# A change to a kernel

A Trainium2 kernel in raw Bass. Each change is traced through the code before it is run; then its result is given, and at the end why.

## The inputs

From the reference program:

~~~python
D_MODEL = 2048
BATCH = 1
SEQ = 256
DEPTH = 1
HEAD_DIM = 128
NSA_HEADS = 8
NSA_KV_HEADS = 2
NSA_GROUP = NSA_HEADS // NSA_KV_HEADS
CMP_BLOCK = 32
CMP_STRIDE = 16
SEL_BLOCK = 64
N_SEL = 16
WINDOW = 512
SEL_QUERY_BLOCK = 64
FORCE_BONUS = 1e4
DSA_HEADS = 8
KV_LATENT = 256
IDX_HEADS = 4
IDX_DIM = 64
DSA_TOPK_MAX = 256
QUERY_BLOCK = 128
GMLP_GROUPS = 8
GMLP_GROUP_DIM = 128
GMLP_WIDTH = GMLP_GROUPS * GMLP_GROUP_DIM
GMLP_CHUNK = 128
N_BRANCHES = 3
BRANCH_WIDTH = D_MODEL // 2
KV_COLS = NSA_KV_HEADS * HEAD_DIM
IN_SPLITS = (NSA_HEADS * HEAD_DIM,
             KV_COLS, KV_COLS,
             KV_COLS, KV_COLS,
             KV_COLS, KV_COLS,
             NSA_HEADS * 3,
             DSA_HEADS * HEAD_DIM,
             KV_LATENT,
             IDX_HEADS * IDX_DIM,
             IDX_DIM,
             IDX_HEADS,
             2 * GMLP_WIDTH,
             N_BRANCHES * D_MODEL)
IN_COLS = sum(IN_SPLITS)
N_GROUPS = 4
EXPERTS_PER_GROUP = 4
~~~

The reference program's inputs, by name, type and shape:

~~~text
x: float32 [1, 256, 2048]
w_in: float32 [1, 2048, 12380]
cmp_w1: float32 [1, 2, 4096, 128]
cmp_w2: float32 [1, 2, 128, 128]
cmp_pe: float32 [1, 2, 32, 128]
w_uk: float32 [1, 8, 256, 128]
w_uv: float32 [1, 8, 256, 128]
kv_norm_g: float32 [1, 256]
gmlp_ln_g: float32 [1, 1024]
gmlp_ln_b: float32 [1, 1024]
gmlp_w_s: float32 [1, 8, 128, 128]
gmlp_b_s: float32 [1, 8, 128]
w_branch: float32 [1, 3, 1024, 2048]
w_out: float32 [1, 2048, 2048]
ln1_g: float32 [1, 2048]
ln1_b: float32 [1, 2048]
router_group_w: float32 [1, 2048, 4]
router_group_b: float32 [1, 4]
router_expert_w: float32 [1, 2048, 16]
router_expert_b: float32 [1, 16]
expert_w_gate: float32 [1, 16, 2048, 512]
expert_w_up: float32 [1, 16, 2048, 512]
expert_w_down: float32 [1, 16, 512, 2048]
ln2_g: float32 [1, 2048]
ln2_b: float32 [1, 2048]
~~~

## The kernel

This version passes the check below. Parts that the changes do not touch are left out, as marked.

~~~python
from contextlib import ExitStack, contextmanager
import numpy as np
import concourse.bass as bass
from concourse import mybir
F32, F32R, I32 = mybir.dt.float32, mybir.dt.float32r, mybir.dt.int32
ALU, ACT, AX = mybir.AluOpType, mybir.ActivationFunctionType, mybir.AxisListType
P = 128
D = 2048
S = 256
T = S // P
KT = D // P
HEADS, KV, HD = 8, 2, 128
GROUP = HEADS // KV
CMP, STRIDE = 32, 16
NC = (S - CMP) // STRIDE + 1
LAT = 256
IH, ID = 4, 64
# ... lines 18 to 20 left out
NB = 3
NG, EG = 4, 4
NE = NG * EG
DE = 512
SLOTS = 64
# ... lines 26 to 35 stand in the diff
NEG = -1e30
TAKEN = -3e38
C_QA, C_KC, C_KS, C_KW, C_GN = 0, 1024, 1536, 2048, 2560
C_QB, C_CKV, C_QI, C_KI, C_UV, C_GM = 2584, 3608, 3864, 4120, 4188, 6236
CW, CG = 16, 32
# ... lines 41 to 44 left out
UNIT = 2048
RAW, SPLIT = 6, 2
QUADS = KT // 4
class Chain:
# ... lines 49 to 55 left out
    def loop(self, count, per):
# ... lines 57 to 63 left out
def build(nc, A, out):
    offset = [1152]
    made = {}
    def at(name, off, shape, dt=F32):
        return nc.alloc_sbuf_tensor_at(name, shape, dt, offset=off)
# ... lines 69 to 73 left out
        made[name] = off
        return at(name, off, shape, dt)
    with ExitStack() as ctx:
        def sem(name):
            return ctx.enter_context(nc.semaphore(name))
        w_in = A["w_in"][0]
        units = []
        def chunk_units(c0):
            for q in range(QUADS):
                src = w_in[q * 512:(q + 1) * 512, c0:c0 + 512].rearrange("(k p) n -> p k n", p=P)
# ... lines 84 to 105 left out
        UB = QUADS + 2
        BR = [2, 0, 1]
        U1 = U0 + NB * 4 * UB
# ... lines 109 to 112 left out
        raw = sb("raw", [P, RAW, UNIT])
# ... lines 114 to 116 left out
        xlo = sb("xlo", [P, KT, S], F32R)
        acc = sb("acc", [P, T, D])
# ... lines 119 to 122 left out
        qaT, qbT = qall[:, 0:HEADS, :], qall[:, HEADS:, :]
        ksT, kwx = sb("ksT", [P, KV, S]), sb("kwx", [P, KV, CW + S])
        vs, vw = sb("vs", [P, T, KV * HD]), sb("vw", [P, T, KV * HD])
        ident = sb("ident", [P, P])
# ... lines 127 to 131 left out
        qst = sb("qst", [P, 2, S])
# ... lines 133 to 135 left out
        khT = sb("khT", [P, 2, S])
# ... lines 137 to 146 left out
        rstd, ssq = sb("rstd", [P, T]), sb("ssq", [P, T])
        l2r = sb("l2r", [P, 512])
        R, O1, O2 = made["acc"], made["o1"], made["o2"]
# ... lines 150 to 173 left out
        rel = at("rel", made["pT"] + 4096, [P, 2, 3 * P])
        top8 = at("top8", made["qst"], [P, T, 8])
        sgn = at("sgn", made["qst"] + 64, [P, T, NGN])
# ... lines 177 to 183 stand in the diff
        xg = at("xg", made["qaT"], [P, KT, 2 * SLOTS])
        yhi, ylo = at("yhi", made["qbT"], [P, 2, 512], F32R), at("ylo", made["qbT"] + 4096, [P, 2, 512], F32R)
# ... lines 186 to 213 stand in the diff
            small[which] += -(-int(np.prod(shape[1:])) * 4 // 32) * 32
            return at(name, off, shape, dt)
        hh, hT = carve(0, "hh", [P, DE]), carve(0, "hT", [P, DE // P, 2 * SLOTS])
        dg = at("dg", made["ksT"], [P, T, P])
        hot, cmb = carve(0, "hot", [P, T, 2 * SLOTS]), carve(0, "cmb", [P, T, 2 * SLOTS])
        bw = at("bw", made["ksT"], [P, KT, NG + NE])
        wsl, lgT = carve(0, "wsl", [P, S], F32R), carve(0, "lgT", [P, S])
        assert small[0] <= made["ksT"] + 8192
        before, ones = carve(1, "before", [P, P]), carve(1, "ones", [P, P])
# ... lines 223 to 226 left out
        top1, top2 = (carve(1, n, [P, T, 1 + NG]) for n in ("top1", "top2"))
        ahead, rank = carve(1, "ahead", [P, T * (1 + NG), 4, 7]), carve(1, "rank", [P, T, NG + NE])
        eg, ed4 = carve(1, "eg", [P, T, NG]), carve(1, "ed4", [P, T, NG])
        ed, gp, wt1, wt2 = (carve(1, n, [P, T]) for n in ("ed", "gp", "wt1", "wt2"))
        sel, comb, pos = (carve(1, n, [P, T, NE]) for n in ("sel", "comb", "pos"))
        cnt, runs = carve(1, "cnt", [P, PASSES]), carve(1, "runs", [P, 4], I32)
        warm, tot = carve(1, "warm", [P, 4]), carve(1, "tot", [P, T, NE])
# ... lines 234 to 239 stand in the diff
        assert small[1] <= made["pT"] + 8192
        main = [ctx.enter_context(nc.psum_tensor(f"main{j}", [P, 2, 512], F32)) for j in range(2)]
        att = ctx.enter_context(nc.psum_tensor("att", [P, 4, 512], F32))
        def sems(names):
            return (sem(n) for n in names.split())
        landed = [sem(f"landed{j}") for j in range(RAW)]
        hi_done, lo_done, unit_used = sems("hi_done lo_done unit_used")
        chunk_out, u1_out = sem("chunk_out"), sem("u1_out")
        step_free = sem("step_free")
        pch, ach, dch = sems("pch ach dch")
        x_in = [sem(f"x_in{q}") for q in range(QUADS)]
        x_ps, x_hi, x_lo, consts, part_hi, part_lo = sems("x_ps x_hi x_lo consts part_hi part_lo")
        part_in = [sem(f"part_in{k}") for k in range(4)]
        gn_in, pe_in, pe_ps, pe_out, early_in, late_in = sems("gn_in pe_in pe_ps pe_out early_in late_in")
        ki_ps, ki_out, ix_ps, ix_sum, ix_mask = sems("ki_ps ki_out ix_ps ix_sum ix_mask")
        c_ssq, c_var, c_std, c_norm, c_ps, c_out = sems("c_ssq c_var c_std c_norm c_ps c_out")
        xp_sum, xp_ps, cs_out, g1_ps, g1_out, cc_ps, cc_out = sems("xp_sum xp_ps cs_out g1_ps g1_out cc_ps cc_out")
        w1_in = [sem(f"w1_in{j}") for j in range(2)]
        ws_ps, ws_out, ws_ok, gsig = sems("ws_ps ws_out ws_ok gsig")
        v_var, v_std, v_nrm, v_ok, mix_ps, mix_u, oc_hi = sems("v_var v_std v_nrm v_ok mix_ps mix_u oc_hi")
        q_st, s_ps, s_max, s_exp, s_scaled = sems("q_st s_ps s_max s_exp s_scaled")
        p_ps, p_out, o_ps, o_hi, att_free = sems("p_ps p_out o_ps o_hi att_free")
# ... lines 262 to 269 stand in the diff
            "moe_const pair_done sel_ok eg_in eg_out ed_in ed_out pos_ps np_ok")
        shared = [(U1 + 10 + j - 6) % RAW if 6 <= j < 6 + RAW else None for j in range(len(places))]
        mlanded = [sem(f"mlanded{j}") if shared[j] is None else landed[shared[j]] for j in range(len(places))]
        mbase = [0 if i is None else 16 * sum(1 for u in range(1, U1 + 4 * QUADS) if u % RAW == i) for i in shared]
        m_used, hot_ok, cmb_ok, xg_ps, xg_out, ws_t, wsl_out = sems("m_used hot_ok cmb_ok xg_ps xg_out ws_t wsl_out")
        silu_ok, h_ok, ht_ps, ht_out, y_ps, y_out, sc_ps, sc_free, y_hi, y_lo = sems("silu_ok h_ok ht_ps ht_out y_ps y_out sc_ps sc_free y_hi y_lo")
        l2_in, l2_var, l2_std, centred, out_ok, out_done = sems(
# ... lines 277 to 364 stand in the diff
        def y_of(d):
            return att[:, d, 0:pieces[d][2]] if d < 4 else main[0][:, 0, 0:pieces[d][2]]
        def scattered(n):
            return main[1][:, n % 2, :] if n < 6 else att[:, n - 4, :]
        def norm_bank(z):
            return att[:, z - 1, :] if z else main[0][:, 1, :]
        def keep_warm(pe, n, to=att[:, 3, 0:P]):
            for _ in range(n):
                pe.matmul(to, ident[:], ident[:], start=True, stop=True, skip_group_check=True)
        def moe_pe(pe, residual_T, route):
            bank = main[(NCH + 2) % 2][:, 0, :]
            lt = bank[:, 0:T * 32].rearrange("p (t n) -> p t n", t=T)[:, :, 0:NG + NE]
            pe.wait_ge(lt_out, 1)
# ... lines 378 to 390 left out
            for t in range(T):
# ... lines 392 to 395 left out
                ins.then_inc(r_ps, 1)
# ... lines 397 to 399 left out
            r_ = main[1][:, 0, :]
            flat = sel[:].rearrange("p t e -> p (t e)")
            pe.matmul(r_[:, 0:T * NE], before[:], flat, start=True, stop=False, skip_group_check=True)
            pe.matmul(r_[:, NE:T * NE], ones[:], sel[:, 0, :], start=False, stop=True,
# ... lines 404 to 414 stand in the diff
                pe.wait_ge(y_lo, before * 4 + c + 1)
                for t in range(T):
                    n = 2 * c + t
                    if n >= 2:
                        pe.wait_ge(sc_free, before * 8 + n)
                    rows, o = wsl[:, t * P:(t + 1) * P], scattered(n)
                    pe.matmul(o, rows, yhi[:, c % 2, :], start=True, stop=False)
                    pe.matmul(o, rows, ylo[:, c % 2, :], start=False, stop=True).then_inc(sc_ps, 1)
            def last_scatter(d, m):
# ... lines 424 to 427 left out
                for t in range(T):
                    n = 2 * d + t
                    pe.wait_ge(sc_free, m * 8 + n)
                    pe.matmul(main[1][:, n % 2, 0:w], wsl[:, t * P:(t + 1) * P].bitcast(F32), ysb[:, c0:c0 + w],
# ... lines 432 to 456 stand in the diff
                        scatter(c, m - 1)
                pe.wait_ge(hot_ok, 1 + m)
                put(0)
                gather(0)
                put(1)
                gather(1)
# ... lines 463 to 469 stand in the diff
                pe.wait_ge(cmb_ok, 1 + m)
                pe.wait_ge(sc_free, 1 if fixed == 0 else m * 8 - 1)
                for t in range(T):
                    pe.transpose(main[1][:, 1, t * P:(t + 1) * P], hot[:, t, :], ident[:])
                for t in range(T):
# ... lines 475 to 488 stand in the diff
                    def bias(z):
                        row = ident[:, z // 2 * 32:z // 2 * 32 + 1].to_broadcast([P, P])
                        pe.matmul(norm_bank(z), row, l2r[:], start=True, stop=False, skip_group_check=True)
                    pe.wait_ge(ht_out, 2 + m * 2)
                    for d, (c, c0, w) in enumerate(pieces):
# ... lines 494 to 506 stand in the diff
                                                stop=(f == DE // P - 1), skip_group_check=True)
                        ins.then_inc(y_ps, 1)
# ... lines 509 to 515 left out
                    for z in range(Z):
                        t, cols = blocks[z]
                        pe.wait_ge(centred, centre_order.index(z) + 1)
                        pe.matmul(norm_bank(z), dg[:, t, :], out_acc[:, t, cols], start=False, stop=True,
                                  skip_group_check=True).then_inc(o_ps, 1)
                    return
                for f in range(DE // P):
# ... lines 523 to 539 stand in the diff
            for m in range(FIRST):
                step(m)
            pe.wait_ge(np_ok, 1)
            turns = pe.value_load(runs[0:1, 0:1], min_val=1, max_val=1 + PAIRS * (PASSES - 1))
            with pe.Fori(0, turns) as m:
                step(m + FIRST, ("loop", m))
            step(turns + FIRST, ("last", turns))
        def act_tail(act, copy_T):
            copy_T(2)
            act.wait_ge(lt_ps, 1)
            act.activation(lgT[:], att[:, 3, 0:S], ACT.Copy).then_inc(lt_out, 1)
            act.activation(warm[:, 0:1], rowok[:], ACT.Sqrt)
            for t in range(T):
                act.wait_ge(t_ps, 4 + t)
                act.activation(xT[:, :, t * P:(t + 1) * P], att[:, t, :].rearrange("p (k s) -> p k s", s=P),
                               ACT.Copy).then_inc(t_out, 1)
# ... lines 556 to 564 stand in the diff
            act.wait_ge(ed_in, 1)
            act.activation(ed[:], ed[:], ACT.Exp).then_inc(ed_out, 1)
            def pair_step(m, final, first=False):
                for q in range(4):
# ... lines 569 to 581 stand in the diff
                if not first:
                    act.wait_ge(sc_ps, m * 8)
                act.activation(wsl[:], main[1][:, 1, 0:S], ACT.Copy)
                for j in range(2):
                    act.wait_ge(ht_ps, 1 + j + m * 2)
                    act.activation(hT[:, 2 * j:2 * j + 2, :].rearrange("p f s -> p (f s)"), main[1 - j][:, 0, 0:256],
                                   ACT.Copy).then_inc(ht_out, 1)
                for c in range(3 if final else 4):
                    if c < 3:
                        act.wait_ge(y_ps, 1 + c + m * 3)
                    else:
                        act.wait_ge(m_used, MU + m * MU)
                    if c >= 2:
                        act.wait_ge(sc_ps, 2 * (c - 1) + m * 8)
                    act.activation(yhi[:, c % 2, :], att[:, c, :], ACT.Copy).then_inc(y_hi, 1)
# ... lines 597 to 608 left out
            turns = act.value_load(runs[0:1, 0:1], min_val=1, max_val=1 + PAIRS * (PASSES - 1))
# ... lines 610 to 627 left out
        def dve_moe(dve, ch):
# ... lines 629 to 635 left out
            rows = T * (1 + NG)
# ... lines 637 to 734 left out
            def final_add(d, m):
                c, c0, w = pieces[d]
                cols = slice(c * 512 + c0, c * 512 + c0 + w)
                for t in range(T):
                    n = 2 * d + t
                    dve.wait_ge(sc_ps, n + 1 + m * 8)
                    dve.tensor_tensor(out_acc[:, t, cols], out_acc[:, t, cols], main[1][:, n % 2, 0:w], ALU.add).then_inc(sc_free, 1)
# ... lines 742 to 746 left out
            def final_adds(m):
# ... lines 748 to 754 left out
                for t in range(T):
                    ins = dve.bn_aggr(bag[:, t, :], bst2[:, t].rearrange("p a b -> p (a b)"))
# ... lines 757 to 771 stand in the diff
                ins.then_inc(acc_ok, 1)
                dve.wait_ge(acc_ok, 1)
            def pair_step(m, first=False):
                dve.wait_ge(ws_t, 1 + m)
                slots((m + 1) % PAIRS, m + 2)
                slot_weights((m + 1) % PAIRS, m + 2)
# ... lines 778 to 786 left out
            turns = dve.value_load(runs[0:1, 0:1], min_val=1, max_val=1 + PAIRS * (PASSES - 1))
# ... lines 788 to 874 left out
        def _(sp):
# ... lines 876 to 893 left out
            for u, (src, k, n) in enumerate(units):
# ... lines 895 to 897 left out
                if SLC0 <= u < SLC0 + 4:
                    n = u - SLC0
                    rows = A["cmp_w1"][0, n // 2, n % 2 * 2048:(n % 2 + 1) * 2048, :]
# ... lines 901 to 904 left out
            for b, n in enumerate(BR):
                with sp.Fori(0, 4) as i:
                    for j in range(UB):
                        u = U0 + b * 4 * UB + j
                        if j < QUADS:
                            src = w_in[j * 512:(j + 1) * 512, bass.ds(C_GM + n * D + i * 512, 512)]
                        else:
                            q = j - QUADS
                            col = (i + 4) % 4 * 512
                            src = A["w_branch"][0, n, q * 512:(q + 1) * 512, bass.ds(col, 512)]
                        load(u, u % RAW, src.rearrange("(k p) n -> p k n", p=P), 4, 512,
                             turn=u - RAW + 1 + i * UB)
            sp.wait_ge(att_free, 9)
            for j, name in enumerate(("ln1_g", "ln1_b")):
                sp.dma_start(gb[j * QUADS:(j + 1) * QUADS, :], A[name][0].rearrange("(q n) -> q n", n=512)).then_inc(gb_in, 16)
            for dst, name in ((wrg, "router_group_w"), (wre, "router_expert_w")):
                sp.dma_start(dst[:].rearrange("p (q k) n -> p q (k n)", k=4),
                             A[name][0].rearrange("(q p k) n -> p q (k n)", p=P, k=4)).then_inc(wr_in, 16)
            sp.dma_start(br[:, 0:NG], A["router_group_b"].to_broadcast([P, NG])).then_inc(br_in, 16)
            sp.dma_start(br[:, NG:NG + NE], A["router_expert_b"].to_broadcast([P, NE])).then_inc(br_in, 16)
            sp.dma_start(l1g[:], A["ln1_g"].to_broadcast([P, D])).then_inc(l1_in, 16)
            sp.dma_start(l1b[:], A["ln1_b"].to_broadcast([P, D])).then_inc(l1_in, 16)
            sp.wait_ge(consts, N_CONST)
            for c in range(3):
                sp.dma_start(l2r[32 * c:32 * c + 1, :], A["ln2_b"][0:1, c * 512:(c + 1) * 512]).then_inc(l1_in, 16)
            for c in range(4):
                for q in range(QUADS):
                    u = U1 + c * QUADS + q
                    if u == U1 + 4:
# ... lines 934 to 941 stand in the diff
            for n in (5, 0, 1, 6, 3, 7):
                t, cols = blocks[n]
# ... lines 944 to 947 left out
                sp.dma_start(out[0, t * P:(t + 1) * P, cols], out_acc[:, t, cols]).then_inc(out_done, 16)
            sp.wait_ge(out_done, 16 * len(blocks))
        @block.gpsimd
        def _(pool):
# ... lines 952 to 955 left out
            for q in range(T):
# ... lines 957 to 964 left out
                pool.affine_select(out=distc[:, q, 0:NC], in_=distc[:, q, 0:NC], compare_op=ALU.is_ge, fill=NEG,
                                   base=q * P - CMP + 1, pattern=[[-STRIDE, NC]], channel_multiplier=1).then_inc(consts, 1)
# ... lines 967 to 1012 left out
        def _(pe):
# ... lines 1014 to 1342 left out
            for c in range(4):
# ... lines 1344 to 1346 left out
                for q in range(QUADS):
# ... lines 1348 to 1362 left out
                    ins.then_inc(unit_used, 1)
                    if u == U1:
                        merged(3)
                    n = u - U1
                    if n == 4:
                        pe.wait_ge(gb_in, 32)
                        for k in range(4):
# ... lines 1370 to 1375 stand in the diff
                        route(n // 4 - 2)
                    if n == 13:
                        pe.wait_ge(gs_ok, 1)
# ... lines 1379 to 1383 left out
        def _(act):
            act.dma_start(pein[:], A["cmp_pe"][0].rearrange("a l d -> (a l) d")).then_inc(pe_in, 16)
            def hi(u, slot, turn=None, n=UNIT, wait=None):
                turn = turn if turn is not None else u // RAW
                act.wait_ge(landed[slot], 16 * (turn + (1 if slot else 0)))
                if wait is not None:
                    act.wait_ge(unit_used, wait)
# ... lines 1391 to 1402 left out
            def evacuate(name):
# ... lines 1404 to 1419 left out
                elif name[0] == "q":
                    dst = qaT if name[1] == "a" else qbT
# ... lines 1422 to 1530 left out
            def exps(i, n_done, nsa):
                act.wait_ge(s_max, n_done)
                for a in range(2):
                    for s_ in range(2 if nsa else 1):
# ... lines 1535 to 1539 left out
                        if nsa:
                            r = 8 + 2 * a + s_
                            ins = act.activation(sC[:, a, s_, 0:NC], sC[:, a, s_, 0:NC], ACT.Exp,
                                                 bias=mx[:, r:r + 1], accum_out=rs[:, r:r + 1])
# ... lines 1544 to 1595 left out
            def copy_T(c):
                act.wait_ge(t_ps, c + 1)
                act.activation(xT[:].rearrange("p k s -> p (k s)"), att[:, 0:2, :].rearrange("p a s -> p (a s)"),
                               ACT.Copy).then_inc(t_out, 1)
            for u in range(U1 + 2, U1 + 16):
                hi_at(u)
                if u in (U1 + 8, U1 + 12):
# ... lines 1603 to 1608 stand in the diff
                                   att[:, 2, 0:2 * KT].rearrange("p (k a q) -> p a q k", k=4, a=2),
                                   ACT.Copy).then_inc(gb_out, 1)
            act_tail(act, copy_T)
        @block.vector
        def _(dve):
            ch = Chain(dve, dch)
            link = ch.link
            def lo(u, slot, value, n=UNIT):
                dve.wait_ge(hi_done, value)
                dve.tensor_tensor(wlo[:, u % SPLIT, 0:n], raw[:, slot, 0:n], whi[:, u % SPLIT, 0:n].bitcast(F32),
                                  ALU.subtract).then_inc(lo_done, 1)
# ... lines 1620 to 1635 left out
            def extra(u):
# ... lines 1637 to 1641 left out
                if u == 9:
# ... lines 1643 to 1645 left out
                    for q in range(T):
# ... lines 1647 to 1649 left out
                        dst = gall[:, :, 8:12].rearrange("p i (a q) -> p i a q", q=2)[:, :, :, q]
# ... lines 1651 to 1658 left out
                if u == 10:
                    dve.wait_ge(ix_ps, 1)
                    for h in range(IH):
                        dst = score if h == 0 else rel[:, h % 2, :]
# ... lines 1663 to 1874 left out
~~~

## The check

Each version is built for the chip and then run in the instruction-level simulator with its race detector on. The run must end, and the outputs must be finite and agree with the reference within bounds. A version can fail by a data race, a semaphore race, a deadlock, NaN or inf, wrong values, a read of memory that it has not written, or a refusal by the build. The simulator fills memory that was never written with NaN and refuses most reads of bytes that still belong to an earlier tile.

## Change 1, to the kernel above

~~~diff
--- before.py
+++ after.py
@@ -26,10 +26,11 @@
 PASSES = -(-S // SLOTS)
 PAIRS = NE // 2
 RC = 32
-MRAW = 19
+RING = 8
 Z = 5
 STEPS = 2 * GROUP
-MU = 24
+MU = 12
+GU = 8
 FIRST = PAIRS - 2
 ALPHA = 2 ** 0.25
 EPS = 1e-5
@@ -177,7 +178,7 @@
         mhi, mlo = at("mhi", O2, [P, KT, S], F32R), at("mlo", made["qaT"], [P, KT, S], F32R)
         xr = at("xr", made["xlo"], [P, T, D])
         xres3 = at("xres3", made["kwx"], [P, T, 512])
-        out_acc = at("out_acc", O2, [P, T, D])
+        xn, out_acc = at("xn", O2, [P, T, D]), at("out_acc", made["xlo"], [P, T, D])
         assert made["wuv"] + 2048 == made["khT"] + 8192 and made["sP"] == made["qst"] + 2048
         l1g, l1b = at("l1g", made["khT"], [P, D]), at("l1b", made["qst"], [P, D])
         xT = at("xT", made["sig"], [P, 4, S])
@@ -186,28 +187,27 @@
         places = [O1, O1 + 8192, made["xhi"], made["xhi"] + 8192, made["acc"], made["acc"] + 8192]
         places += [made["raw"] + (U1 + 10 + j) % RAW * 8192 for j in range(RAW)]
         places += [made[name] + (U1 + 14) % SPLIT * 8192 for name in ("whi", "wlo")]
-        once = range(len(places), len(places) + 3)
-        places += [O2, O2 + 8192, made["qbT"]]
+        places += [made["xlo"], made["xlo"] + 8192, made["qbT"]]
         assert made["sig"] + 8192 <= made["cT"] + 2048
         places += [made[name] + (U1 + 15) % SPLIT * 8192 for name in ("whi", "wlo")]
-        router_place = len(places)
         places.append(made["sig"])
-        NP = len(places)
-        places += [made["khT"], made["qst"]]
+        raw_at = {(places[j] - made["raw"]) // 8192: j for j in range(6, 6 + RAW)}
+        w_at = [(12, 17), (13, 18)] if places[12] < places[17] else [(17, 12), (18, 13)]
+        ring = [(0, 1), (2, 3), (4, 5), *((raw_at[n], raw_at[n + 1]) for n in range(0, RAW, 2)), *w_at]
+        first = [*ring[:7], (14, 15), ring[7], (16, 19)]
+        assert len(ring) == RING and all(places[a] + 8192 == places[b] for a, b in ring + first[:9])
+        NF = len(first)
+        IN_HALVES = (5, 6, 8, 9, NF, NF + 1)
         mraw = [at(f"mraw{j}", o, [P, UNIT]) for j, o in enumerate(places)]
-        second_round = [j for j in range(NP) if j not in once]
-        GROWN = NP + len(second_round)
-        ring = second_round[:4] + [NP, NP + 1] + second_round[4:]
-        assert len(ring) == MRAW
+        mtwo = {a: at(f"mtwo{a}", places[a], [P, 2 * UNIT]) for a, _ in ring + first[:9]}
         def place(g):
-            if g < NP:
-                return g
-            return second_round[g - NP] if g < GROWN else ring[(g - GROWN) % MRAW]
+            return first[g] if g < NF else ring[(g - NF) % RING]
         def user_before(g):
-            return max((e for e in range(g) if place(e) == place(g)), default=None)
-        LOOP0, LAST0 = (FIRST * MU - GROWN) % MRAW, (FIRST * MU + MU - GROWN) % MRAW
-        L2R = MU - MRAW
-        l2g, l2b, ysb = (at(n, places[ring[(LAST0 + L2R + j) % MRAW]], [P, D]) for j, n in enumerate(("l2g", "l2b", "ysb")))
+            return max(e for e in range(g) if place(e) == place(g))
+        LOOP0, LAST0 = (FIRST * MU - NF) % RING, (FIRST * MU + MU - NF) % RING
+        L2R = GU // 2
+        l2g, l2b, ysb = (at(n, places[j], [P, D]) for n, j in zip(
+            ("l2g", "l2b", "ysb"), (*ring[(LAST0 + L2R) % RING], ring[(LAST0 + L2R + 1) % RING][0])))
         small = [made["ksT"], made["pT"]]
         def carve(which, name, shape, dt=F32):
             off = small[which]
@@ -234,6 +234,7 @@
         fold = carve(1, "fold", [P, NG + NE])
         sums, gbr = carve(1, "sums", [P, 2, NG + NE]), carve(1, "gbr", [P, 2, NG + NE])
         gb, gbT = at("gb", made["cT"], [2 * QUADS, 512]), carve(1, "gbT", [P, 2 * KT])
+        gbx, gbX = at("gbx", made["acc"] + 8192, [4, D // 2]), carve(1, "gbX", [P, 2 * KT])
         wrg, wre = at("wrg", made["ddsa"], [P, KT, NG]), at("wre", made["dist"], [P, KT, NE])
         nmr = carve(1, "nmr", [P, T])
         wc = carve(1, "wc", [P, 2])
@@ -262,8 +263,8 @@
         uk_in = [sem(f"uk_in{j}") for j in range(4)]
         kv_ps, kh_out, vh_out = sems("kv_ps kh_out vh_out")
         m_ps, m_hi, m_lo, xr_in, out_free = sems("m_ps m_hi m_lo xr_in out_free")
-        l1_in, l1_var, l1_std, l1_mul, z_ok, acc_ok, gb_in, gb_ps, gb_out = sems(
-            "l1_in l1_var l1_std l1_mul z_ok acc_ok gb_in gb_ps gb_out")
+        l1_in, l1_var, l1_std, l1_mul, z_ok, acc_ok, gb_in, gbx_in, gb_ps, gb_out = sems(
+            "l1_in l1_var l1_std l1_mul z_ok acc_ok gb_in gbx_in gb_ps gb_out")
         rt_ok, wr_in, br_in, gw_ok, gs_ok, gs_ps, t_ps, t_out, lt_ps, lt_out, r_ps = sems(
             "rt_ok wr_in br_in gw_ok gs_ok gs_ps t_ps t_out lt_ps lt_out r_ps")
         moe_const, pair_done, sel_ok, eg_in, eg_out, ed_in, ed_out, pos_ps, np_ok = sems(
@@ -277,88 +278,91 @@
             "l2_in l2_var l2_std centred out_ok out_done")
         def view(tensor, slot, k, n):
             return tensor[:, slot, 0:k * n].rearrange("p (k n) -> p k n", n=n)
-        def expert_unit(r, pair, quarters=False):
+        def expert_unit(r, pair):
             e = pair * 2 + r % 2
-            if r < 4 * QUADS:
-                q, name = r // 4, ("expert_w_gate", "expert_w_up")[r % 4 // 2]
-                rows = A[name][0, bass.ds(e, 1), q * 512:(q + 1) * 512, :]
+            if r < GU:
+                h, name = r // 4, ("expert_w_gate", "expert_w_up")[r % 4 // 2]
+                rows = A[name][0, bass.ds(e, 1), h * 1024:(h + 1) * 1024, :]
                 return rows.rearrange("a (p k) f -> p a (k f)", p=P)
-            if quarters:
-                c = (r - 4 * QUADS) // 2
-                return A["expert_w_down"][0, bass.ds(e, 1), :, c * 512:(c + 1) * 512].rearrange("a (f p) n -> p (a f) n", p=P)
-            kf = (r - 4 * QUADS) // 2
-            return A["expert_w_down"][0, bass.ds(e, 1), kf * P:(kf + 1) * P, :].rearrange("a p d -> p a d")
+            j = (r - GU) // 2
+            return A["expert_w_down"][0, bass.ds(e, 1), j * 256:(j + 1) * 256, :].rearrange("a (p i) d -> p a (i d)", p=P)
+        def down_quarter(c, a):
+            return A["expert_w_down"][0, bass.ds((PAIRS - 1) * 2 + a, 1), :, c * 512:(c + 1) * 512].rearrange(
+                "a (f p) n -> p (a f) n", p=P)
         pieces = [(0, 0, 512), (1, 0, 512), (2, 0, 512), (3, 0, 256), (3, 256, 256)]
         blocks = [(n % T, slice(n // T * 512, (n // T + 1) * 512)) for n in range(4 * T)]
-        def loads_of(g):
-            return 2 if NP <= g < NP + 4 else 1
         centre_order = (0, 5, 1, 2, 3, 6, 4, 7)
-        def landed_value(r, m, turns):
+        def signals(g, j):
+            a, b = place(g)
+            return j == a or (j == b and g in IN_HALVES)
+        def landed_value(r, m, turns, half):
             if m is not None:
                 g = m * MU + r
-                j = place(g)
-                return j, mbase[j] + 16 * sum(loads_of(e) for e in range(g + 1) if place(e) == j)
-            base = LOOP0 if turns[0] == "loop" else LAST0
-            j = ring[(base + r) % MRAW]
-            static = sum(loads_of(e) for e in range(FIRST * MU) if place(e) == j)
-            turn = sum(1 for e in range(MU) if ring[(LOOP0 + e) % MRAW] == j)
-            here = sum(1 for e in range(r + 1) if ring[(base + e) % MRAW] == j)
+                j = place(g)[half if g in IN_HALVES else 0]
+                return j, mbase[j] + 16 * sum(signals(e, j) for e in range(g + 1))
+            last = turns[0] == "last"
+            base = LAST0 if last else LOOP0
+            j = ring[(base + r) % RING][half if last and r >= GU else 0]
+            static = sum(signals(e, j) for e in range(FIRST * MU))
+            turn = sum(1 for e in range(MU) if ring[(LOOP0 + e) % RING][0] == j)
+            here = sum(1 for e in range(r + 1) if ring[(base + e) % RING][half if last and e >= GU else 0] == j)
             return j, mbase[j] + 16 * (static + here) + turns[1] * (16 * turn)
-        def load_unit(sp, r, pair, j, quarters=False):
-            dst = mraw[j][:].unsqueeze(1)
-            if quarters and r >= 4 * QUADS:
-                dst = mraw[j][:].rearrange("p (f n) -> p f n", n=512)
-            sp.dma_start(dst, expert_unit(r, pair, quarters)).then_inc(mlanded[j], 16)
+        def load_unit(sp, r, pair, where):
+            sp.dma_start(mtwo[where[0]][:].unsqueeze(1), expert_unit(r, pair)).then_inc(mlanded[where[0]], 16)
         def load_half(sp, g, i):
-            j, cols = place(g), slice(i * UNIT // 2, (i + 1) * UNIT // 2)
-            sp.dma_start(mraw[j][:, cols].unsqueeze(1), expert_unit(g % MU, g // MU)[:, :, cols]).then_inc(mlanded[j], 16)
-        def load_last(sp, r, i, signal):
-            cols = slice(i * 256, (i + 1) * 256)
-            dst = mraw[ring[(LAST0 + r) % MRAW]][:].rearrange("p (f n) -> p f n", n=512)
-            sp.dma_start(dst[:, :, cols], expert_unit(r, PAIRS - 1, True)[:, :, cols]).then_inc(signal, 16)
-        def first_units(sp, some):
-            for r in some:
-                if r < 4:
-                    sp.wait_ge(unit_used, U1)
-                elif r < 6:
-                    sp.wait_ge(m_ps, 8)
-                elif r < 6 + RAW:
-                    sp.wait_ge(lo_done, U1 + 11 + r - 6)
-                elif r == router_place:
-                    sp.wait_ge(r_ps, T)
-                else:
-                    sp.wait_ge(unit_used, U1 + 4 * QUADS - (1 if r < 8 + RAW else 0))
-                load_unit(sp, r, 0, r)
+            j, cols = place(g)[i], slice(i * UNIT, (i + 1) * UNIT)
+            sp.dma_start(mraw[j][:].unsqueeze(1), expert_unit(g % MU, g // MU)[:, :, cols]).then_inc(mlanded[j], 16)
+        def quarter_place(c, a):
+            return ring[(LAST0 + GU + c // 2 * 2 + a) % RING][c % 2]
+        def load_quarter(sp, c, a, cols, signal):
+            dst = mraw[quarter_place(c, a)][:].rearrange("p (f n) -> p f n", n=512)
+            sp.dma_start(dst[:, :, cols], down_quarter(c, a)[:, :, cols]).then_inc(signal, 16)
         def moe_loads(sp):
-            first_units(sp, range(6, NP))
-            for w in range(2):
-                for g in (NP + 2 * w, NP + 2 * w + 1):
-                    sp.wait_ge(lt_out, g - NP + 2)
-                    load_half(sp, g, 0)
-                for g in (NP + 2 * w, NP + 2 * w + 1):
-                    sp.wait_ge(m_used, user_before(g) + 1)
-                    load_half(sp, g, 1)
-            for g in range(NP + 4, FIRST * MU):
-                if user_before(g) is None:
-                    sp.wait_ge(acc_ok, 1)
-                else:
-                    sp.wait_ge(m_used, user_before(g) + 1)
+            sp.wait_ge(lo_done, U1 + 11)
+            load_half(sp, 5, 1)
+            for g in (3, 4):
+                sp.wait_ge(lo_done, U1 + 7 + 2 * g)
+                load_unit(sp, g, 0, place(g))
+            sp.wait_ge(lo_done, U1 + 16)
+            load_half(sp, 5, 0)
+            late = (U1 + 15) % SPLIT
+            sp.wait_ge(unit_used, U1 + 15)
+            load_half(sp, 6, 1 - late)
+            load_half(sp, 8, 1 - late)
+            sp.wait_ge(unit_used, U1 + 16)
+            load_half(sp, 6, late)
+            load_half(sp, 8, late)
+            load_half(sp, 9, 0)
+            sp.wait_ge(r_ps, T)
+            load_half(sp, 9, 1)
+            sp.wait_ge(z_ok, 2 * QUADS)
+            load_unit(sp, 7, 0, place(7))
+            sp.wait_ge(lt_out, 3)
+            for g in (NF, NF + 1):
+                load_half(sp, g, 0)
+            for g in (NF, NF + 1):
+                sp.wait_ge(m_used, user_before(g) + 1)
+                load_half(sp, g, 1)
+            for g in range(NF + 2, FIRST * MU):
+                sp.wait_ge(m_used, user_before(g) + 1)
                 load_unit(sp, g % MU, g // MU, place(g))
             sp.wait_ge(np_ok, 1)
             turns = sp.value_load(runs[0:1, 0:1], min_val=1, max_val=1 + PAIRS * (PASSES - 1))
             with sp.Fori(0, turns) as m:
                 sp.wait_ge(pair_done, m + 1)
                 for r in range(MU):
-                    sp.wait_ge(m_used, m * MU + FIRST * MU + r - MRAW + 1)
-                    load_unit(sp, r, (m + FIRST) % PAIRS, ring[(LOOP0 + r) % MRAW])
-            for r in range(MU):
-                sp.wait_ge(m_used, turns * MU + FIRST * MU + r - MRAW + 1)
-                if r < MU - 2:
-                    load_unit(sp, r, PAIRS - 1, ring[(LAST0 + r) % MRAW], quarters=True)
-                else:
-                    load_last(sp, r, 0, mlanded[ring[(LAST0 + r) % MRAW]])
-            for r in range(MU - 2, MU):
-                load_last(sp, r, 1, wr_in)
+                    sp.wait_ge(m_used, m * MU + FIRST * MU + r - RING + 1)
+                    load_unit(sp, r, (m + FIRST) % PAIRS, ring[(LOOP0 + r) % RING])
+            for r in range(GU):
+                sp.wait_ge(m_used, turns * MU + FIRST * MU + r - RING + 1)
+                load_unit(sp, r, PAIRS - 1, ring[(LAST0 + r) % RING])
+            for c in range(4):
+                for a in range(2):
+                    if c % 2 == 0:
+                        sp.wait_ge(m_used, turns * MU + FIRST * MU + GU + c + a - RING + 1)
+                    load_quarter(sp, c, a, slice(0, 512 if c < 3 else 256), mlanded[quarter_place(c, a)])
+            for a in range(2):
+                load_quarter(sp, 3, a, slice(256, 512), wr_in)
             sp.wait_ge(m_used, turns * MU + FIRST * MU + L2R + 2)
             for dst, name in ((l2g, "ln2_g"), (l2b, "ln2_b")):
                 sp.dma_start(dst[:], A[name].to_broadcast([P, D])).then_inc(l2_in, 16)
@@ -404,11 +408,11 @@
                       skip_group_check=True).then_inc(pos_ps, 1)
             pe.matmul(main[1][:, 1, 0:T * NE], ones[:], flat, start=True, stop=True).then_inc(r_ps, 1)
             keep_warm(pe, 5)
-            pe.wait_ge(z_ok, T)
             def gather(q):
+                pe.wait_ge(z_ok, 2 * q + 2)
                 for k in range(4 * q, 4 * q + 4):
                     for t in range(T):
-                        ins = pe.matmul(att[:, q, k % 4 * P:(k % 4 + 1) * P], xr[:, t, k * P:(k + 1) * P], hot[:, t, :],
+                        ins = pe.matmul(att[:, q, k % 4 * P:(k % 4 + 1) * P], xn[:, t, k * P:(k + 1) * P], hot[:, t, :],
                                         start=(k % 4 == 0 and t == 0), stop=(t == 1), skip_group_check=True)
                 ins.then_inc(xg_ps, 1)
             def scatter(c, before):
@@ -432,25 +436,34 @@
                               start=True, stop=True).then_inc(sc_ps, 1)
             def step(m, turns=None):
                 fixed = m if turns is None else None
-                def unit(r):
-                    j, value = landed_value(r, fixed, turns)
-                    return mraw[j], mlanded[j], value
-                def gate_up(q):
-                    pe.wait_ge(xg_out, 1 + q + m * 4)
+                def unit(r, half):
+                    j, value = landed_value(r, fixed, turns, half)
+                    return mlanded[j], value
+                def tile(r, half):
+                    if fixed is not None:
+                        return mraw[place(fixed * MU + r)[half]]
+                    return mraw[ring[((LAST0 if turns[0] == "last" else LOOP0) + r) % RING][half]]
+                def arrived(r, half):
+                    if half == 0 or (fixed is not None and fixed * MU + r in IN_HALVES):
+                        landed_, value = unit(r, half)
+                        pe.wait_ge(landed_, value)
+                def gate_up(h):
                     for w in range(2):
-                        for a in range(2):
-                            _, landed_, value = unit(4 * q + 2 * w + a)
-                            pe.wait_ge(landed_, value)
-                        for kk in range(4):
-                            k = 4 * q + kk
+                        for kk in range(8):
+                            k = 8 * h + kk
+                            if kk % 4 == 0:
+                                if w == 0:
+                                    pe.wait_ge(xg_out, 1 + k // 4 + m * 4)
+                                for a in range(2):
+                                    arrived(4 * h + 2 * w + a, kk // 4)
                             for a in range(2):
-                                src = unit(4 * q + 2 * w + a)[0]
+                                src = tile(4 * h + 2 * w + a, kk // 4)
                                 half = slice(a * SLOTS, (a + 1) * SLOTS)
-                                ins = pe.matmul(main[0][half, w, :], xg[:, k, half], src[:, kk * DE:(kk + 1) * DE],
+                                ins = pe.matmul(main[0][half, w, :], xg[:, k, half], src[:, kk % 4 * DE:(kk % 4 + 1) * DE],
                                                 start=(k == 0), stop=(k == KT - 1))
-                                if kk == 3:
+                                if kk == 7:
                                     ins.then_inc(m_used, 1)
-                                elif kk == 1 and fixed == 0 and q == 0:
+                                elif kk == 3 and fixed == 0 and h == 0 and w == 0:
                                     ins.then_inc(lt_out, 1)
                 def put(c):
                     if fixed != 0:
@@ -463,7 +476,6 @@
                 put(2)
                 gate_up(0)
                 gather(2)
-                gate_up(1)
                 if fixed != 0:
                     pe.wait_ge(y_lo, m * 4)
                 gather(3)
@@ -475,14 +487,17 @@
                     ins = pe.matmul(main[1][:, 1, S:S + 2], cmb[:, t, :], ones[:, 0:2], start=(t == 0), stop=(t == 1),
                                     skip_group_check=True)
                 ins.then_inc(ws_t, 1)
-                gate_up(2)
-                gate_up(3)
+                gate_up(1)
                 put(3)
                 for j in range(2):
                     pe.wait_ge(h_ok, 1 + j + m * 2)
-                    for f in range(2):
-                        ins = pe.transpose(main[1 - j][:, 0, f * P:(f + 1) * P], hh[:, (2 * j + f) * P:(2 * j + f + 1) * P],
-                                           ident[:])
+                    cols = hh[:, j * 256:(j + 1) * 256]
+                    if turns is not None and turns[0] == "last":
+                        cols = cols.rearrange("p (i f) -> p i f", i=2)
+                    else:
+                        cols = cols.rearrange("p (f i) -> p i f", i=2)
+                    for i in range(2):
+                        ins = pe.transpose(main[1 - j][:, 0, i * P:(i + 1) * P], cols[:, i, :], ident[:])
                     ins.then_inc(ht_ps, 1)
                 if turns is not None and turns[0] == "last":
                     pe.wait_ge(l1_in, 80)
@@ -494,13 +509,13 @@
                         if d == 2:
                             pe.wait_ge(sc_free, 1 + m * 8)
                         for a in range(2):
-                            _, landed_, value = unit(4 * QUADS + 2 * c + a)
+                            landed_, value = unit(GU + c // 2 * 2 + a, c % 2)
                             pe.wait_ge(landed_, value)
                         if d == 4:
                             pe.wait_ge(wr_in, 64)
                         for f in range(DE // P):
                             for a in range(2):
-                                src = unit(4 * QUADS + 2 * c + a)[0]
+                                src = tile(GU + c // 2 * 2 + a, c % 2)
                                 half = slice(a * SLOTS, (a + 1) * SLOTS)
                                 ins = pe.matmul(y_of(d)[half], hT[:, f, half],
                                                 src[:, f * 512 + c0:f * 512 + c0 + w], start=(f == 0),
@@ -523,17 +538,16 @@
                     if f % 2 == 0:
                         pe.wait_ge(ht_out, 1 + f // 2 + m * 2)
                     for a in range(2):
-                        _, landed_, value = unit(4 * QUADS + 2 * f + a)
-                        pe.wait_ge(landed_, value)
+                        arrived(GU + f // 2 * 2 + a, f % 2)
                     for c in range(4):
                         if f == 0 and c == 2:
                             pe.wait_ge(sc_free, 1 + m * 8)
                         for a in range(2):
-                            src = unit(4 * QUADS + 2 * f + a)[0]
+                            src = tile(GU + f // 2 * 2 + a, f % 2)
                             half = slice(a * SLOTS, (a + 1) * SLOTS)
                             ins = pe.matmul(att[half, c, :], hT[:, f, half], src[:, c * 512:(c + 1) * 512],
                                             start=(f == 0), stop=(f == DE // P - 1))
-                            if c == 3:
+                            if c == 3 and f % 2:
                                 ins.then_inc(m_used, 1)
                             elif f == DE // P - 1 and a == 1:
                                 ins.then_inc(y_ps, 1)
@@ -556,9 +570,12 @@
             act.wait_ge(l1_var, 1)
             act.activation(rstd[:], bag[:, :, 1], ACT.Sqrt).then_inc(l1_std, 1)
             act.wait_ge(l1_mul, 1)
-            for t in range(T):
-                act.activation(xr[:, t, :], xr[:, t, :], ACT.Identity, bias=nmr[:, t:t + 1],
-                               scale=rstd[:, t:t + 1]).then_inc(z_ok, 1)
+            for q in range(4):
+                half = slice(q // 2 * 1024, (q // 2 + 1) * 1024)
+                for t in range(T):
+                    src = xr[:, t, half].rearrange("p (c k m b) -> p b k c m", c=2, k=4, b=2)[:, q % 2]
+                    act.activation(xn[:, t, q * 512:(q + 1) * 512].rearrange("p (k c m) -> p k c m", k=4, c=2), src, ACT.Identity,
+                                   bias=nmr[:, t:t + 1], scale=rstd[:, t:t + 1]).then_inc(z_ok, 1)
             act.activation(warm[:, 1:2], rowok[:], ACT.Exp)
             act.wait_ge(eg_in, 1)
             act.activation(eg[:], eg[:], ACT.Exp).then_inc(eg_out, 1)
@@ -569,13 +586,13 @@
                     act.wait_ge(xg_ps, 1 + q + m * 4)
                     for k in range(4 * q, 4 * q + 4):
                         ins = act.activation(xg[:, k, :], att[:, q, k % 4 * P:(k % 4 + 1) * P], ACT.Identity,
-                                             bias=gbT[:, KT + k:KT + k + 1], scale=gbT[:, k:k + 1])
+                                             bias=gbX[:, KT + k:KT + k + 1], scale=gbX[:, k:k + 1])
                     ins.then_inc(xg_out, 1)
                     if first and q == 1:
                         act.activation(warm[:, 2:3], rowok[:], ACT.Silu)
                 act.wait_ge(ws_t, 1 + m)
                 act.activation(wc[:], main[1][:, 1, S:S + 2], ACT.Copy).then_inc(wsl_out, 1)
-                act.wait_ge(m_used, 4 * QUADS + m * MU)
+                act.wait_ge(m_used, GU + m * MU)
                 for j in range(2):
                     cols = slice(j * 256, (j + 1) * 256)
                     act.activation(hh[:, cols], main[0][:, 0, cols], ACT.Silu).then_inc(silu_ok, 1)
@@ -757,15 +774,15 @@
                 link(ins)
                 dve.tensor_scalar(bag[:, :, 1], bag[:, :, 1], EPS, None, ALU.add).then_inc(l2_var, 1)
             def start_sum():
-                dve.wait_ge(m_used, once[1] + 1)
+                dve.wait_ge(m_used, GU)
                 dve.wait_ge(l1_in, 80)
-                dve.wait_ge(z_ok, T)
+                dve.wait_ge(z_ok, 2 * QUADS)
                 for t in range(T):
-                    for q in range(QUADS):
-                        cols = slice(q * 512, (q + 1) * 512)
-                        ins = dve.scalar_tensor_tensor(out_acc[:, t, cols].rearrange("p (m k) -> p m k", k=4),
-                                                       xr[:, t, cols].rearrange("p (k m) -> p m k", k=4), ALPHA,
-                                                       l1g[:, cols].rearrange("p (m k) -> p m k", k=4), ALU.mult, ALU.mult)
+                    for h in range(2):
+                        cols = slice(h * 1024, (h + 1) * 1024)
+                        ins = dve.scalar_tensor_tensor(out_acc[:, t, cols].rearrange("p (m k) -> p m k", k=8),
+                                                       xn[:, t, cols].rearrange("p (k m) -> p m k", k=8), ALPHA,
+                                                       l1g[:, cols].rearrange("p (m k) -> p m k", k=8), ALU.mult, ALU.mult)
                 link(ins)
                 for t in range(T):
                     ins = dve.scalar_tensor_tensor(out_acc[:, t, :], l1b[:], ALPHA, out_acc[:, t, :], ALU.mult, ALU.add)
@@ -934,8 +951,16 @@
                         sp.wait_ge(unit_used, U1 - 2)
                         for j in range(4):
                             sp.dma_start(x_of(j), A["x"][0, :, j * 512:(j + 1) * 512].rearrange("(t p) d -> p t d", p=P)).then_inc(xr_in, 16)
+                    if u == U1 + 6:
+                        sp.wait_ge(m_ps, 8)
+                        for j, name in enumerate(("ln1_g", "ln1_b")):
+                            sp.dma_start(gbx[2 * j:2 * j + 2, :], A[name][0].rearrange("(h n) -> h n", h=2)).then_inc(gbx_in, 16)
                     if u in (U1 + 7, U1 + 9, U1 + 11):
-                        first_units(sp, range(u - U1 - 7, u - U1 - 5))
+                        g = (u - U1 - 7) // 2
+                        sp.wait_ge(unit_used, U1)
+                        if g == 2:
+                            sp.wait_ge(gb_ps, 2)
+                        load_unit(sp, g, 0, place(g))
                     src = A["w_out"][0, q * 512:(q + 1) * 512, c * 512:(c + 1) * 512]
                     load(u, u % RAW, src.rearrange("(k p) n -> p k n", p=P), 4, 512)
             moe_loads(sp)
@@ -1370,6 +1395,13 @@
                             ins = pe.transpose(att[:, 2, k * 8:(k + 1) * 8], gb[:].rearrange("r (m k) -> r k m", k=4)[:, k, :],
                                                ident[0:2 * QUADS, 0:2 * QUADS])
                         ins.then_inc(gb_ps, 1)
+                    if n == 8:
+                        pe.wait_ge(gbx_in, 32)
+                        pe.wait_ge(gb_out, 1)
+                        for k in range(8):
+                            ins = pe.transpose(att[:, 2, 128 + k * 4:128 + (k + 1) * 4],
+                                               gbx[:].rearrange("r (m k) -> r k m", k=8)[:, k, :], ident[0:4, 0:4])
+                        ins.then_inc(gb_ps, 1)
                     if n in (6, 10, 14):
                         residual_T(n // 4 - 1)
                     if n in (8, 12):
@@ -1603,6 +1635,11 @@
                     copy_T((u - U1) // 4 - 2)
                 if u == U1 + 2:
                     merged(3)
+                if u == U1 + 11:
+                    act.wait_ge(gb_ps, 2)
+                    act.activation(gbX[:].rearrange("p (a h k) -> p a h k", a=2, h=2),
+                                   att[:, 2, 128:128 + 2 * KT].rearrange("p (k a h) -> p a h k", k=8, a=2),
+                                   ACT.Copy).then_inc(gb_out, 1)
                 if u == U1 + QUADS + 3:
                     act.wait_ge(gb_ps, 1)
                     act.activation(gbT[:].rearrange("p (a q k) -> p a q k", a=2, k=4),
~~~

### Trace

1. Hunks in order.
   - Constants: `RING = 8`, `MU = 12`, `GU = 8`.
   - Tiles: `xn` at O2, `out_acc` moved to xlo, `places` become pairs, `mtwo` views, l2g/l2b/ysb places.
   - `gbx` at acc+8192, carve `gbX`, semaphore `gbx_in`.
   - `expert_unit`, `landed_value`, the load order, and the loop and last loads.
   - PE: `gather` waits, `gate_up`, `hh` transposes, down matmuls.
   - ACT: eight normalise instructions and `gbX` scale/bias. DVE: `start_sum`.
   - SP at U1+6/7/9/11, PE at n==8, ACT at U1+11.

2. Shapes. A gate unit is 1024 rows as `(p k)`, k=8, so tile kk contracts rows h*1024+8p+kk. Does `xn` match? Old `start_sum` shows that xr position 512q+128k+m holds column 512q+4m+k. Column 8m'+k8 in a half has c=m'//64, k=k8%4, m=2(m'%64)+k8//4. The source `(c k m b) -> b k c m` at b=q%2 lands at q*512+128k+64c+m2, which is tile k8=4b+k, column m'=64c+m2. `start_sum` with k=8 restores natural order. The source has three free dims. Layout agrees.

3. `gbX`: gbx row 2j+h holds half h of gain or bias. Transpose k writes four columns at 128+4k in order (a h). ACT stores (a h k), so gain is column 8h+k and bias is KT+8h+k, as `xg` reads it. The carve adds 128 bytes; the region total cannot be formed from the printed lines.

4. Down units: rows 256j+2p+i, halves i. Transposes take `(f i) -> p i f`, giving hh column 256j+2p+i. The last step takes `(i f)`, matching `(f p)` in `down_quarter`. Both agree.

5. Ring arithmetic. `ring` has 3+3+2=8 pairs, `first` 7+1+1+1=10. w_at pairs are whi slots 0,1 and wlo slots 0,1. LOOP0=(72-10)%8=6, LAST0=74%8=2. Static g=12 uses ring[2], user 2, waits m_used 3; g=17 uses ring[7], user 8, waits 9; g=18 waits 11. `m_used` rises 1..8 at kk==7 and 9..12 at c==3 with f odd, the order of the units.

6. Loop: r≥8 at m=0 waits 72+r-7, the user r-8. Last, r=0 is ring[2], last used by loop r=4, count 72+12(turns-1)+5; the wait is that number. Does the repeated LOOP0 break a second trip? At m=1, r=0 ring[6] was used by r=8 (count 81) while the m_used wait is 77. `pair_done, m + 1` stands before the loads; the old ring (24 over 19) had the same shape of gap, and the producer of `pair_done` is left out. No fault is shown by the printed lines.

7. Quarters: c=0,a=0 goes to ring[2] half 0 and waits turns*12+72+1, user r=0. c=2 waits +3, user r=2. The odd c follows behind the same pair's wait. Landing values: r=8, half 0 counts e=0 and e=8; half 1 counts only quarters plus static halves. Piece d=4 waits wr_in 64 = 32+32. l2g/l2b take ring[6] and ysb ring[7][0], used by r=4,5; the wait is +6, and quarters occupy ring[2..5].

8. First loads. g=10,11 half 0 wait lt_out 3: one from ACT plus two from PE at kk==3, h==0, w==0, and PE itself waits lt_out 1 first. Tile half 0 of units 0 and 1 is read by then. Half 1 waits m_used 1 and 2. Units 6 and 8 load slot 1-late after unit_used U1+15, slot late after U1+16. Consistent.

9. Raw slots: half (5,1) is slot 5 after lo_done U1+11; pairs (0,1), (2,3) after U1+13, U1+15; slot 4 after U1+16. The old line freed the slot of unit U1+10+i at lo_done U1+11+i, so the new numbers are right exactly when U1%6==1. U1=U0+72, and U0 is left out. The odd sequence 5-half-1, 3, 4, 5-half-0 fits that value, but no printed line proves it.

10. Unit 7 at xlo waits z_ok 8: ACT has read all xr by then. The PE transposes of xr precede, because ACT waited t_ps, and the DVE statistics precede l1_var. Who then protects unit 7 from `out_acc`? `start_sum` waits m_used 8, which includes unit 7. The old value once[1]+1=16 was also the end of all gate/up units, so no new cycle forms.

11. `xn` over mhi: ACT writes it after l1_mul, which depends on all output chunks. Gather q waits z_ok 2q+2, the two t writes of that q. Gate-up 0 waits xg_out 1 and 2, gathers 2 and 3 follow, then gate-up 1 waits 3 and 4; no cycle.

12. Unit 9 uses qbT, which yhi/ylo share. Its reads end at f=1 and y_ps rises at f==3, so ACT's write is ordered. Its sig half waits r_ps T, as the old router place did. khT and qst leave the ring, so the removed acc_ok wait protects nothing.

13. gbx: DMA into acc+8192 after m_ps 8, the condition the old places 4 and 5 used. PE reads at n==8 after gbx_in 32 and after gb_out 1, so ACT's read of att bank 2 is over. SP loads unit 2 over gbx after gb_ps 2. SP blocks there before raw U1+11, while PE needs only units to U1+8: no deadlock. ACT reads bank 2 at U1+11 after gb_ps 2. The PE blocks at n=10 feed banks 0-1 by `copy_T`, and n=12 needs a later hi. The Trainium skill's PSUM page says that two engines on one bank and quadrant collide; no printed PE write touches bank 2 there.

14. Weighing: layouts, counters and overlays close. The riskiest new access is unit 7's DMA over xr followed by `out_acc` over it, closed by z_ok 8 and `dve.wait_ge(m_used, GU)`. What remains is the hard-coded raw slot order and left-out lines. A pass is forecast, a data race being the next candidate.

Verdict before the run: it passes the check (chance of passing: 79 in 100).

### Result

The version read memory that it had not written, or went out of bounds.

~~~text
RuntimeError: Attempt to read data for sbuf tensor mraw0_135 (id: 92) accessed memory that's potentially conflicting with
  - mtwo0_163 (line 69, 
~~~

## Trying a fix

The message refuses a read through mraw0_135, whose id is 92, because the bytes conflict with mtwo0_163; line 69 belongs to the mtwo0_163 entry, where the text is cut. `load_unit` now writes a whole pair through `mtwo[where[0]]`, but `tile` returns `mraw[place(fixed * MU + r)[half]]`. Unit 0 has `first[0] = (0, 1)`, so its DMA gives both halves to mtwo0, and `gate_up(0)` reads them as mraw0 and mraw1. Both are separate `at` allocations, and a semaphore wait does not change which tile owns the bytes. The `mtwo` line set this off. Every paired place has the same slip. One repair is one tile per pair, with halves as slices of it. Mending the `mraw` list covers `tile`, `load_half` and `load_quarter` together; only 16 and 19 are unpaired.

~~~diff
--- before.py
+++ after.py
@@ -199,6 +199,8 @@
         NF = len(first)
         IN_HALVES = (5, 6, 8, 9, NF, NF + 1)
-        mraw = [at(f"mraw{j}", o, [P, UNIT]) for j, o in enumerate(places)]
         mtwo = {a: at(f"mtwo{a}", places[a], [P, 2 * UNIT]) for a, _ in ring + first[:9]}
+        part_of = {j: (a, i) for a, b in ring + first[:9] for i, j in enumerate((a, b))}
+        mraw = [mtwo[part_of[j][0]][:, part_of[j][1] * UNIT:(part_of[j][1] + 1) * UNIT] if j in part_of
+                else at(f"mraw{j}", o, [P, UNIT]) for j, o in enumerate(places)]
         def place(g):
             return first[g] if g < NF else ring[(g - NF) % RING]
~~~

Each paired place belongs to one pair, so whole loads, half loads, quarters and matmul reads now go through the same `mtwo` tile, while 16 and 19 keep their own. Addresses, counts and waits stay, and no space is added. The new risk is slicing an access pattern again with `[:]`, which ordinary indexing should allow. The first expert matmul was refused, so a later fault in values or ordering may still be hidden; the recounted ring waits favour a pass. Chance of passing: 80 in 100.

The patched version passed the check.

The run confirms the cause: with the paired halves sliced from `mtwo`, the check passed; nothing was run on a chip. The patch only quiets the check by making load and read use one allocation; it adds no wait and gives up neither an overlap nor the doubled loads. The loads of 16 and 19 keep their `mraw` tiles and need no mending. No hunk was tested alone.

## Why change 1 failed

The rule comes from the check: bytes belong to the tensor that last wrote them, and most reads under another overlapping allocation are refused. Equal addresses and a counted semaphore do not change the owner. The kernel before the change was safe because it wrote and read the expert units through `mraw[j]` alone.

The patch moves no byte, count or wait. `UNIT` floats are 8192 bytes, and the assert on `ring + first[:9]` puts each second half exactly there.

On a chip. Only the checker objects to this; by the code and the pages no harm to the result on a chip follows (not run).

The trace in hindsight. No step compared the writer's name with the reader's. Step 1 lists "`mtwo` views", though `at` calls `nc.alloc_sbuf_tensor_at`, which makes separate allocations and not views. Steps 5 and 6 then recount places, users and wait values, and take a load through `mtwo[where[0]]` and a read through `mraw` as one tile. Setting `load_unit` beside `return mraw[place(fixed * MU + r)[half]]`, for unit 0, would have shown it.

Their numbers hold on recount: LOOP0 6, LAST0 2, waits 3, 9 and 11. Step 6's gap, a wait of 77 against a user counted at 81, is also right and left to `pair_done`; the patched version keeps those lines and the run found no fault there. Step 14's "overlays close" was the false summary: it covered timing and bytes, never the writer's name. Its next candidate, a data race, was not the reported failure.

To carry over. When a change adds a second fixed allocation over the same bytes, such as a double-width one for larger loads, match for each read the allocation that last wrote its bytes against the allocation it reads through; equal addresses and correct waits do not satisfy this simulator's ownership check.
